# A change to a kernel

A Trainium2 kernel in raw Bass. Each change is traced through the code before it is run; then its result is given, and at the end why.

## The inputs

From the reference program:

~~~python
D_MODEL = 1024
BATCH = 1
SEQ = 512
DEPTH = 1
DEC_BATCH = 8
DEC_SEQ = 4
PAST_LEN = 2048
PAGE_SIZE = 128
HEAD_DIM = 64
ROT_DIM = HEAD_DIM // 4
ROPE_THETA = 500000.0
H_A = 8
KV_A = 2
H_IDX = 8
D_IDX = 64
TOPK_IDX = 256
QBLK_A = 128
H_B = 8
MOBA_BLOCK = 256
TOPK_BLK = 3
QBLK_B = 32
N_GROUPS = 4
EXPERTS_PER_GROUP = 8
N_EXPERTS = N_GROUPS * EXPERTS_PER_GROUP
TOPK_EXPERT = 2
D_EXPERT = 256
MOE_BLK = 128
RMS_EPS = 1e-6
MIX_SPLIT = (H_A * HEAD_DIM, KV_A * HEAD_DIM, KV_A * HEAD_DIM, H_IDX * D_IDX, D_IDX, H_IDX,
             H_B * HEAD_DIM, H_B * HEAD_DIM, H_B * HEAD_DIM, D_MODEL, D_MODEL)
D_IN = sum(MIX_SPLIT)
kernel_name = 'dsa_moba_gated_hier_moe_step'
_drawn_inputs = setup_inputs
def setup_inputs(seed: int = 0) -> dict:
    key = jax.random.key(seed)
    ks = jax.random.split(key, 24)
    n_pages = PAST_LEN // PAGE_SIZE
    n_pool = (DEC_BATCH * n_pages * 5) // 4
    nrm = jax.random.normal
    f32 = jnp.float32
    page_table = jax.random.permutation(ks[7], n_pool)[:DEC_BATCH * n_pages].reshape(DEC_BATCH, n_pages).astype(jnp.int32)
    return {
        'x_prompt': nrm(ks[0], (BATCH, SEQ, D_MODEL), f32),
        'x_sample': nrm(ks[1], (DEC_BATCH, DEC_SEQ, D_MODEL), f32),
        'cache_k_a': nrm(ks[2], (DEPTH, n_pool, PAGE_SIZE, KV_A, HEAD_DIM), f32),
        'cache_v_a': nrm(ks[3], (DEPTH, n_pool, PAGE_SIZE, KV_A, HEAD_DIM), f32),
        'cache_k_idx': nrm(ks[4], (DEPTH, n_pool, PAGE_SIZE, D_IDX), f32),
        'cache_k_b': nrm(ks[5], (DEPTH, n_pool, PAGE_SIZE, H_B, HEAD_DIM), f32),
        'cache_v_b': nrm(ks[6], (DEPTH, n_pool, PAGE_SIZE, H_B, HEAD_DIM), f32),
        'page_table': page_table,
        'w_in': nrm(ks[8], (DEPTH, D_MODEL, D_IN), f32) * D_MODEL ** -0.5,
        'w_br_a': nrm(ks[9], (DEPTH, H_A * HEAD_DIM, D_MODEL), f32) * (H_A * HEAD_DIM) ** -0.5,
        'w_br_b': nrm(ks[10], (DEPTH, H_B * HEAD_DIM, D_MODEL), f32) * (H_B * HEAD_DIM) ** -0.5,
        'w_out': nrm(ks[11], (DEPTH, D_MODEL, D_MODEL), f32) * D_MODEL ** -0.5,
        'g_mix': 1.0 + 0.01 * nrm(ks[12], (DEPTH, D_MODEL), f32),
        'g_ffn': 1.0 + 0.01 * nrm(ks[13], (DEPTH, D_MODEL), f32),
        'w_grp': nrm(ks[14], (DEPTH, D_MODEL, N_GROUPS), f32) * D_MODEL ** -0.5,
        'b_grp': 0.01 * nrm(ks[15], (DEPTH, N_GROUPS), f32),
        'w_exp': nrm(ks[16], (DEPTH, D_MODEL, N_EXPERTS), f32) * D_MODEL ** -0.5,
        'b_exp': 0.01 * nrm(ks[17], (DEPTH, N_EXPERTS), f32),
        'w_e_gate': nrm(ks[18], (DEPTH, N_EXPERTS, D_MODEL, D_EXPERT), f32) * D_MODEL ** -0.5,
        'w_e_up': nrm(ks[19], (DEPTH, N_EXPERTS, D_MODEL, D_EXPERT), f32) * D_MODEL ** -0.5,
        'w_e_down': nrm(ks[20], (DEPTH, N_EXPERTS, D_EXPERT, D_MODEL), f32) * D_EXPERT ** -0.5,
        'g_final': 1.0 + 0.01 * nrm(ks[21], (D_MODEL,), f32),
    }
def setup_inputs(seed=0):
    import zlib
    import numpy as np
    out = dict(_drawn_inputs(seed))
    spreads = {}
    factors = {'b_grp': 27.272, 'b_exp': 4.233, 'g_final': 30.141, 'g_mix': 2.82, 'g_ffn': 3.025}
    for name, (base, spread) in spreads.items():
        noise = np.random.default_rng([zlib.crc32(name.encode()), seed]).standard_normal(out[name].shape)
        drawn = base * np.exp(spread * noise) if base else spread * noise
        out[name] = __import__('jax').numpy.asarray(drawn.astype(out[name].dtype))
    for name, factor in factors.items():
        out[name] = (out[name] * factor).astype(out[name].dtype)
    return out
~~~

## The kernel

This version passes the check below. Parts that the changes do not touch are left out, as marked.

~~~python
from contextlib import ExitStack
import numpy as np
import concourse.bass as bass
from concourse import mybir
F32 = mybir.dt.float32
F32R = mybir.dt.float32r
I32 = mybir.dt.int32
ALU = mybir.AluOpType
ACT = mybir.ActivationFunctionType
AX = mybir.AxisListType
P = 128
D = 1024
KD = D // P
SEQ = 512
TP = SEQ // P
NB, NQ = 8, 4
SR = NB * NQ
TT = TP + 1
# ... lines 19 to 22 left out
SLOT = 8
# ... lines 24 to 26 left out
NCK = PAST // (P * SLOT_B)
POOL = NB * NPG * 5 // 4
NR = 8
HD = 64
ROT = HD // 4
THETA = 500000.0
H = 8
PAIRS = H // 2
KVW = 2 * HD
QW = H * HD
# ... lines 37 to 41 left out
NG, EPG = 4, 8
NE = NG * EPG
# ... lines 44 to 46 left out
IDX_SCALE = H ** -0.5 * HD ** -0.5
# ... lines 48 to 62 left out
def rows_of(t):
    return P if t < TP else SR
def const_pack():
    cols, at = [], {}
    def put(name, a):
        full = np.zeros((P, a.shape[1]), np.float32)
        full[:a.shape[0]] = a
        at[name] = (sum(c.shape[1] for c in cols), a.shape[1])
        cols.append(full)
    i = np.arange(P)
    put("ident", np.eye(P))
# ... lines 74 to 81 left out
    both = [(own + 4 * NQ * g == np.arange(SR)[None, :]) * 1.0 for g in range(2)]
    head = row // NQ % H
    put("gathered", np.concatenate(both, axis=1))
    put("spread", np.tile(np.concatenate([x.T for x in both], axis=1), (P // SR, 1)))
# ... lines 86 to 88 left out
    put("gathered_j", np.concatenate([x * (head % 4 == j)[:, None] for j in range(4) for x in both], axis=1))
    put("head_of", (head[:, None] == np.arange(H)[None, :]) * 1.0)
    put("own_b", (head[:, None] == np.arange(QW)[None, :] // HD) * 1.0)
    put("own_a", (head[:, None] // 4 == np.arange(KVW)[None, :] // HD) * 1.0)
    put("before", (i[:, None] < i[None, :]) * 1.0)
    half = ROT // 2
    inv = np.float32(THETA) ** (-np.arange(half, dtype=np.float32) / np.float32(half))
    pos = np.concatenate([np.arange(SEQ), PAST + np.tile(np.arange(NQ), NB)])
    ang = (pos.astype(np.float32)[:, None] * inv.astype(np.float32)[None, :]).astype(np.float64)
# ... lines 98 to 105 left out
    for_rows = np.concatenate([np.where((x @ seen) > 0, 0.0, MASKED) for x in both], axis=1)
# ... lines 107 to 118 left out
    return np.concatenate(cols, axis=1), at
# ... lines 120 to 122 left out
        self.eng, self.sem, self.n = eng, sem, {}
# ... lines 124 to 134 left out
        sem = ready or self.sem
# ... lines 136 to 147 left out
def build(nc, a, o):
    with ExitStack() as ctx:
        def sb(name, shape, dt=F32):
            return ctx.enter_context(nc.sbuf_tensor(name, shape, dt))
# ... lines 152 to 159 left out
        s.va = sb("va", [SR, KVW])
        s.wi = sb("wi", [P, TT, H])
        s.bank = ctx.enter_context(nc.psum_tensor("bank", [P, 8, 512], F32))
        s.h2 = nc.dram_tensor("h2_rows", (NTOK, D), F32, kind="Internal").ap()
        s.y = nc.dram_tensor("expert_rows", (2 * NTOK, D), F32, kind="Internal").ap()
        s.logit = sb("logit", [P, TT, NG + NE])
        s.w12 = sb("w12", [P, 2, TT])
        s.xp = s.hT[:, :, :].rearrange("p k r -> p (k r)")[:, 0:TP * D].rearrange("p (t d) -> p t d", d=D)
        with ExitStack() as attn:
# ... lines 169 to 173 left out
            with ExitStack() as samp:
# ... lines 175 to 178 left out
                s.kbS, s.vbS = ss("kbS", [P, PAIRS, SR]), ss("vbS", [SR, QW])
                s.ring = ss("ring", [P, NR, SLOT_B * QW])
                with nc.cleanup_on_exit():
                    s.arrived = [nc.alloc_semaphore(f"sm_in{r}") for r in range(NR)]
                    with ExitStack() as qkv:
                        def sq(name, shape, dt=F32):
                            return qkv.enter_context(nc.sbuf_tensor(name, shape, dt))
# ... lines 186 to 193 stand in the diff
                            prompt(nc, s, a)
                    with nc.cleanup_on_exit():
                        sample(nc, s, a)
            s.wo, s.uT = sa("w_o", [P, KD, D]), sa("uT", [P, KD, NTOK])
            s.xs = sa("x_sample", [SR, D])
# ... lines 199 to 214 left out
def sample_sets():
    b, a = [(g, c) for g in range(2) for c in range(NCK)], [(g, f) for g in range(2) for f in range(2)]
    return [(kind, *at) for kind, sets in (("b", b), ("a", a), ("vb", b), ("va", a)) for at in sets]
UNITS = [(*at, u) for at in sample_sets() for u in range(4)]
# ... lines 219 to 222 left out
def gather_unit(pool, s, a, n):
    kind, g, c, u = UNITS[n]
    b = 4 * g + u
    e, wide = (SLOT_B, SLOT_B * QW) if kind in ("b", "vb") else (SLOT, SLOT * KVW)
    index = s.rows_b[:, b * NCK + c:b * NCK + c + 1] if kind in ("b", "vb") else s.rows[:, 2 * b + c:2 * b + c + 1]
    cache = a[("cache_v_" if kind[0] == "v" else "cache_k_") + kind[-1]][0]
    r, _ = place_of(n)
    pool.indirect_dma_start(s.ring[:, r, 0:wide], None, cache.rearrange("g (p e) h d -> (g p) (e h d)", e=e),
                            bass.IndirectOffsetOnAxis(index, 0)).then_inc(s.arrived[r], 16)
def project(nc, s, a, o):
    w_in = a["w_in"][0].rearrange("(k p) n -> p k n", p=P)
    GROUPS = ["kv", "qi", "qa", "kb", "qb", "vb"]
    COLS = {"kv": [(C_KA, 2 * KVW), (C_KI, HD + H)], "qi": [(C_QI, QW)], "qa": [(C_QA, QW)],
            "kb": [(C_KB, QW)], "qb": [(C_QB, QW)], "vb": [(C_VB, QW)]}
    WID = {g: sum(w for _, w in COLS[g]) for g in GROUPS}
    ITEMS = [(g, t) for g in GROUPS for t in range(TT)]
    NNAT = 3
    KI0 = 2 * KVW
# ... lines 241 to 244 left out
    with ExitStack() as ctx:
        def sb(name, shape, dt=F32):
            return ctx.enter_context(nc.sbuf_tensor(name, shape, dt))
        def sem(name):
            return nc.alloc_semaphore(name)
# ... lines 250 to 260 left out
        rt = sb("rt", [P, 2, H, ROT])
# ... lines 262 to 270 left out
        w_used = sem("pj_w_used")
        one_ready, ss_ready, mean_ready, root_ready = (sem("pj_" + n) for n in ("one", "square", "mean", "root"))
        h_ready, hT_done, hT_kept = sem("pj_h_ready"), sem("pj_hT_done"), sem("pj_hT_kept")
        proj_done, nat_ready = sem("pj_proj_done"), sem("pj_nat_ready")
        rot_ready, tr_done, tr_kept = sem("pj_rot_ready"), sem("pj_tr_done"), sem("pj_tr_kept")
# ... lines 276 to 282 stand in the diff
        natural = [n for n, (g, t) in enumerate(ITEMS) if g != "vb"]
        order = {n: i for i, n in enumerate(natural)}
        def n_chunks(g):
            return 3 if g == "kv" else 4
        def nat_stores(upto, ring):
            n = 0
            for i in range(ring, upto, NNAT):
                g, t = ITEMS[natural[i]]
                n += {"kv": 3, "kb": 1 if t < TP else 4}.get(g, 0)
            return 16 * n
        @block.sync
        def _(sp):
            def weights(gi):
                at = 0
                for c, n in COLS[GROUPS[gi]]:
                    sp.dma_start(w[:, gi % 2, :, at:at + n], w_in[:, :, c:c + n]).then_inc(w_in_s[gi % 2], 16)
                    at += n
            def tokens(t):
                sp.dma_start(x[:, t, :], a["x_prompt"][0, t * P:(t + 1) * P, :]).then_inc(x_in[t], 16)
            n_id = AT["ident"][1]
            tokens(0)
            sp.dma_start(s.consts[:, 0:n_id], a["consts"][:, 0:n_id]).then_inc(i_in, 16)
            sp.dma_start(gmix[:, :], a["g_mix"].to_broadcast([P, D])).then_inc(g_in, 16)
# ... lines 306 to 309 left out
            sp.dma_start(x[0:SR, TP, :], a["x_sample"].rearrange("b q d -> (b q) d")).then_inc(x_in[TP], 16)
            sp.dma_start(s.consts[:, n_id:], a["consts"][:, n_id:]).then_inc(c_in, 16)
            weights(1)
            sp.dma_start(table[:, :], a["page_table"].rearrange("b g -> (b g)").unsqueeze(0)
                         .to_broadcast([P, NB * NPG])).then_inc(table_in, 16)
            for gi in range(2, len(GROUPS)):
                sp.wait_ge(w_used, gi - 1)
                weights(gi)
            for n, (g, t) in enumerate(ITEMS):
                if g != "vb":
                    continue
# ... lines 321 to 327 stand in the diff
        def w_arrived(gi):
            return 16 * sum(len(COLS[GROUPS[k]]) for k in range(gi % 2, gi + 1, 2))
# ... lines 330 to 337 stand in the diff
                pool.wait_ge(rot_ready, order[n] + 1)
                i = order[n] % NNAT
                rows = slice(t * P, (t + 1) * P)
                if g == "kv" and t < TP:
                    pool.dma_start(o["k_a_p"][rows, :], nat[:, i, 0:KVW]).then_inc(stored[i], 16)
                    pool.dma_start(o["v_a_p"][rows, :], nat[:, i, KVW:2 * KVW]).then_inc(stored[i], 16)
                    pool.dma_start(o["k_idx_p"][rows, :], nat[:, i, KI0:KI0 + HD]).then_inc(stored[i], 16)
                elif g == "kv":
                    pool.dma_start(o["k_a_s"], nat[0:SR, i, 0:KVW]).then_inc(stored[i], 16)
                    pool.dma_start(o["v_a_s"], nat[SR:2 * SR, i, 0:KVW]).then_inc(stored[i], 16)
                    pool.dma_start(o["k_idx_s"], nat[2 * SR:3 * SR, i, 0:HD]).then_inc(stored[i], 16)
                elif t < TP:
                    pool.dma_start(o["k_b_p"][rows, :], nat[:, i, 0:QW]).then_inc(stored[i], 16)
# ... lines 351 to 357 left out
        def _(act):
# ... lines 359 to 361 left out
            def square(t):
# ... lines 363 to 366 left out
                nc.scalar.activation(junk[0:rows, :], x[0:rows, t, :], ACT.Square,
                                     accum_out=ss[0:rows, t:t + 1]).then_inc(ss_ready, 1)
# ... lines 369 to 372 left out
            def keep_hT(t):
                for c in range(2):
                    act.wait_ge(hT_done, 2 * t + c + 1)
                    nc.scalar.copy(s.hT[:, 4 * c:4 * c + 4, t * P:t * P + rows_of(t)],
                                   bank[:, 6 + c, :].rearrange("p (k r) -> p k r", k=4)[:, :, 0:rows_of(t)])\
                        .then_inc(hT_kept, 1)
            def keep_transposed(n):
                g, t = ITEMS[n]
# ... lines 381 to 383 left out
                if g == "kv":
                    at = P if t < TP else 2 * SR
                    nc.scalar.copy(s.kaT[:, c], tb[:, 0:rows_of(t)])
                    nc.scalar.copy(s.kiT[:, c], tb[:, at:at + rows_of(t)]).then_inc(tr_kept, 1)
                elif t < TP:
                    dst = {"qi": qiT, "qa": s.qaT, "qb": s.qbT, "kb": s.kbT}[g]
                    src = tb.rearrange("p (k r) -> p k r", k=4)
                    if g in ("qa", "qb"):
                        nc.scalar.mul(dst[:, :, c], src, SCALE).then_inc(tr_kept, 1)
                    else:
                        nc.scalar.copy(dst[:, :, c], src).then_inc(tr_kept, 1)
                else:
                    dst = {"qi": s.qiS, "qa": s.qaS, "qb": s.qbS, "kb": s.kbS}[g]
                    nc.scalar.copy(dst[:, :, :], tb[:, 0:P].rearrange("p (k r) -> p k r", k=4)).then_inc(tr_kept, 1)
            def keep_projected(n):
                g, t = ITEMS[n]
# ... lines 400 to 406 stand in the diff
                        last = nc.scalar.copy(s.vbS[:, c * P:(c + 1) * P], src[c * SR:(c + 1) * SR, 0:P])
                    last.then_inc(nat_ready, 1)
                    return
                i = order[n]
                if i >= NNAT:
# ... lines 412 to 415 left out
                if t < TP:
                    dst, src = dst[:, 0:WID[g]], src[:, 0:WID[g]]
                    if g == "qa":
                        dst = dst.rearrange("p (j a d) -> p a j d", a=2, d=HD)
                        src = src.rearrange("p (a j d) -> p a j d", a=2, d=HD)
                    nc.scalar.copy(dst, src).then_inc(nat_ready, 1)
                elif g == "kv":
                    nc.scalar.copy(dst[0:2 * SR, 0:P], src[0:2 * SR, 0:P])
                    nc.scalar.copy(dst[2 * SR:3 * SR, 0:HD + H], src[2 * SR:3 * SR, 0:HD + H]).then_inc(nat_ready, 1)
                else:
                    nc.scalar.copy(dst[:, 0:P], src[:, 0:P]).then_inc(nat_ready, 1)
# ... lines 427 to 438 left out
            for n in range(len(ITEMS)):
# ... lines 440 to 449 left out
            if len(ITEMS) - 1 in order:
                keep_transposed(len(ITEMS) - 1)
        @block.vector
        def _(dve):
            link = Chain(dve, chain_v)
            nc.vector.memset(ss[:, :], 1.0).then_inc(one_ready, 1)
            def normalised(t):
# ... lines 457 to 462 left out
                link(nc.vector.reciprocal(rr[0:rows, t:t + 1], ss[0:rows, t:t + 1]))
# ... lines 464 to 469 left out
            def rotate(b, part, nh, cos, sin):
# ... lines 471 to 473 left out
                cos = cos.unsqueeze(1).to_broadcast([n, nh, ROT])
                sin = sin.unsqueeze(1).to_broadcast([n, nh, ROT])
# ... lines 476 to 479 left out
                nc.vector.tensor_tensor(v[:, :, 0:hf], rc[:, :, 0:hf], rs[:, :, hf:ROT], ALU.subtract)
                return nc.vector.tensor_tensor(v[:, :, hf:ROT], rc[:, :, hf:ROT], rs[:, :, 0:hf], ALU.add)
            def prompt_rows(g, t, b):
                cos, sin = (const(s, n)[:, t * ROT:(t + 1) * ROT] for n in ("cos", "sin"))
                every = slice(0, P)
# ... lines 485 to 491 stand in the diff
                src = b[:, KI0:KI0 + HD].unsqueeze(1).to_broadcast([P, 2, HD])
                link(nc.vector.tensor_copy(b[:, 384:512].rearrange("p (a d) -> p a d", a=2), src), rot_ready)
            def sample_rows(g, b):
                cos, sin = const(s, "cos_s"), const(s, "sin_s")
# ... lines 496 to 500 left out
                link(nc.vector.tensor_scalar(s.wi[0:SR, TP, :], b[ki, HD:HD + H], IDX_SCALE, None, ALU.mult))
# ... lines 502 to 526 left out
            for n, (g, t) in enumerate(ITEMS):
# ... lines 528 to 531 left out
                if n in order:
                    dve.wait_ge(nat_ready, n + 1)
                    b = nat[:, order[n] % NNAT, :]
                    if t < TP:
# ... lines 536 to 540 left out
                if n >= ROUND0:
                    items = len(ITEMS) - ROUND0
# ... lines 543 to 545 left out
            for f, r, suffix, rows in ((tabf, rowf, "", s.rows), (tabf_b, rowf_b, "_b", s.rows_b)):
                n, hp = f.shape[1], f.shape[2]
                mine = const(s, "page_of" + suffix).unsqueeze(1).to_broadcast([P, n, hp])
# ... lines 549 to 555 left out
        def _(pe):
            pe.wait_ge(i_in, 16)
            ident = const(s, "ident")
            def turn_tokens(t):
                rows = rows_of(t)
                pe.wait_ge(h_ready, t + 1)
                for c in range(2):
                    if t >= 1:
                        pe.wait_ge(hT_kept, 2 * t + c - 1)
                    for k in range(4):
                        kk = 4 * c + k
                        last = nc.tensor.transpose(bank[:, 6 + c, k * P:k * P + rows],
                                                   h[0:rows, t % 2, kk * P:(kk + 1) * P], ident[0:rows, 0:rows])
                    last.then_inc(hT_done, 1)
            def transposes(n):
                g, t = ITEMS[n]
                i = order[n]
                pe.wait_ge(rot_ready, i + 1)
                if i >= 2:
                    pe.wait_ge(tr_kept, i - 1)
                b = nat[:, i % NNAT, :]
                out = bank[:, 4 + i % 2, :]
                if t == TP:
                    r = n_chunks(g) * SR
                    last = nc.tensor.transpose(out[:, 0:r], b[0:r, 0:P], ident[0:r, 0:r])
                elif g == "kv":
                    nc.tensor.transpose(out[:, 0:P], b[:, 0:P], ident)
                    last = nc.tensor.transpose(out[:, P:2 * P], b[:, 384:512], ident)
                else:
                    for j in range(PAIRS):
                        last = nc.tensor.transpose(out[:, j * P:(j + 1) * P], b[:, j * P:(j + 1) * P], ident)
                last.then_inc(tr_done, 1)
            def products(n):
                g, t = ITEMS[n]
                gi = GROUPS.index(g)
# ... lines 591 to 594 left out
                if n >= 4:
                    pe.wait_ge(nat_ready, n - 3)
                if t < TP:
# ... lines 598 to 615 left out
            def index_scores(q):
                t, j = IDX[q]
                if q == 0:
                    pe.wait_ge(tr_kept, order[ITEMS.index(("qi", TP - 1))] + 1)
# ... lines 620 to 628 left out
            for n in range(len(ITEMS)):
# ... lines 630 to 636 left out
            if len(ITEMS) - 1 in order:
                transposes(len(ITEMS) - 1)
def topk_round(link, scores, best):
    link(nc_max(link, best, scores))
    link(nc_replace(link, scores, best))
def nc_max(link, best, scores):
    return link.eng.max(best, scores)
# ... lines 644 to 651 stand in the diff
        def sem(name):
            return nc.alloc_semaphore(name)
# ... lines 654 to 660 stand in the diff
        on_ready, oT_done, oT_kept = sem("pr_on_ready"), sem("pr_oT_done"), sem("pr_oT_kept")
        chain_v = sem("pr_vector_chain")
        bank = s.bank
        block = ctx.enter_context(nc.Block())
# ... lines 665 to 670 stand in the diff
            for k in range(NIDX):
                for u in range(4):
                    b, f = 4 * (k // 2) + u, k % 2
                    pool.wait_ge(exp_done, 2 * (4 * k + u + 1))
                    pool.indirect_dma_start(s.ring[:, k, u * SLOT * HD:(u + 1) * SLOT * HD], None, keys,
                                            bass.IndirectOffsetOnAxis(s.rows[:, 2 * b + f:2 * b + f + 1], 0))\
                        .then_inc(s.arrived[k], 16)
            for n in range(NR - NIDX):
                pool.wait_ge(exp_done, 2 * (4 * NIDX + 3 * n + 2))
                gather_unit(pool, s, a, n)
        @block.tensor
        def _(pe):
            ident = const(s, "ident")
            def scores(m):
                _, kind, t, j = ITEMS[m]
                if m >= 2:
                    pe.wait_ge(exp_done, 2 * (m - 1))
                for half in range(2):
                    r = slice(half * HD, half * HD + HD)
                    qT = s.qaT if kind == "a" else s.qbT
                    kT = s.kaT[r, 0:width(t)] if kind == "a" else s.kbT[r, j, 0:width(t)]
                    last = nc.tensor.matmul(bank[:, 2 * (m % 2) + half, 0:width(t)], qT[r, j, t * P:(t + 1) * P], kT,
# ... lines 693 to 704 stand in the diff
                                                   prob[:, m % 3, half, c * P:(c + 1) * P], ident)
                last.then_inc(tr_done, 1)
# ... lines 707 to 724 stand in the diff
            for m in range(n + 3):
                if m < n:
                    scores(m)
                if 1 <= m < n + 1:
# ... lines 729 to 746 stand in the diff
                if m >= 2:
                    act.wait_ge(weighed, m - 1)
                nc.scalar.copy(probT[:, m % 2, :, 0:width(t)], bank[:, 4:6, 0:width(t)]).then_inc(tr_kept, 1)
            def keep_out(g):
                kind, t = GROUPS[g]
                act.wait_ge(oT_done, g + 1)
                nc.scalar.copy((s.oaT if kind == "a" else s.obT)[:, :, t * P:(t + 1) * P],
                               bank[:, 4, :].rearrange("p (j r) -> p j r", j=PAIRS)).then_inc(oT_kept, 1)
            for m in range(n + 3):
                if m < n:
# ... lines 757 to 764 stand in the diff
            def tops(m):
                _, kind, t, _ = ITEMS[m]
                dve.wait_ge(qk_done, m + 1)
                two = bank[:, 2 * (m % 2):2 * (m % 2) + 2, :]
                if kind == "a" and t > 0:
                    w, bias = slice(0, width(t)), s.score[:, t, 0:width(t)]
                else:
                    w, bias = slice(t * P, (t + 1) * P), const(s, "causal")
                bias = bias.unsqueeze(1).to_broadcast([P, 2, w.stop - w.start])
                link(nc.vector.tensor_tensor(two[:, :, w], two[:, :, w], bias, ALU.add))
                if m >= 4:
                    dve.wait_ge(exp_done, 2 * (m - 3))
# ... lines 777 to 795 stand in the diff
    HALF = P * SLOT
    STEPS = [("i", g, f, 0) for g in range(G) for f in range(2)]
    NI = len(STEPS)
    STEPS = [(step,) * 4 for step in STEPS]
    parts = [("b", g, c, j) for g in range(G) for c in range(NCK) for j in range(PAIRS)]
# ... lines 801 to 810 left out
    with ExitStack() as ctx:
        def sb(name, shape, dt=F32):
            return ctx.enter_context(nc.sbuf_tensor(name, shape, dt))
        def sem(name):
            return nc.alloc_semaphore(name)
# ... lines 816 to 821 left out
        wrow = sb("wrow", [P, G, H])
# ... lines 823 to 830 left out
        ntop = sb("ntop_s", [P, 4])
        total = sb("total_s", [P, 4])
        inv = sb("inv_s", [P, 4])
# ... lines 834 to 836 left out
        o = {"b": sb("o_b", [P, G, QW]), "a": sb("o_a", [P, G, KVW])}
# ... lines 838 to 845 left out
        top_done, exp_done, norm_done = sem("sm_top_done"), sem("sm_exp_done"), sem("sm_norm_done")
# ... lines 847 to 849 left out
        bank = s.bank
# ... lines 851 to 854 left out
        def halves(n, h):
            return sum(at <= (n, h) for at in HALVES)
        def last_b(r):
            return NI + PAIRS * (r + 1) + 2
        def pv_before(m):
            return sum(NSET[x] + 1 for x, _ in SOFT[:m])
        def unit_at(kind, g, c, u):
            if kind == "i":
                return 2 * g + c, 64
            return place_of(UNITS.index((kind, g, c, u)))
# ... lines 865 to 874 left out
        def _(pool):
            for n in range(NR - NIDX, len(UNITS)):
                if n < NR:
                    pool.wait_ge(tr_done, 2 * (n - NR + NIDX) + 2)
                else:
                    k0, g0, c0, u0 = UNITS[n - NR]
                    if k0 in "ba":
                        last = max(x for x, st in enumerate(STEPS) if st[u0] and st[u0][0:3] == (k0, g0, c0))
                        pool.wait_ge(tr_done, halves(last, u0 // 2))
                    else:
                        pool.wait_ge(pv_done, pv_before(SOFT.index((k0[1], g0))) + c0 + 1)
                gather_unit(pool, s, a, n)
        @block.tensor
        def _(pe):
            ident = const(s, "ident")
            def turn(n):
                for h in range(2):
# ... lines 892 to 895 left out
                    for u in (2 * h, 2 * h + 1):
                        if not STEPS[n][u]:
                            continue
                        kind, g, c, part = STEPS[n][u]
                        slot, landed = unit_at(kind, g, c, u)
                        if part == 0:
                            pe.wait_ge(arrived[slot], landed)
                        for e in range(4):
                            at = {"b": e * QW + part * P, "a": (4 * part + e) * P, "i": u * SLOT * HD + e * P}[kind]
                            last = nc.tensor.transpose(bank[:, u, e * P:(e + 1) * P], ring[:, slot, at:at + P], ident)
                    last.then_inc(tr_done, 1)
            def scores(n):
                pe.wait_ge(kT_kept, halves(n, 1))
                for u in range(4):
                    if not STEPS[n][u]:
                        continue
                    kind, g, c, part = STEPS[n][u]
                    if kind == "i":
# ... lines 914 to 919 left out
                    elif kind == "b":
# ... lines 921 to 938 left out
            def queries():
                for g in range(G):
                    last = nc.tensor.matmul(bank[:, XB[1], g * H:(g + 1) * H],
                                            const(s, "spread", SR)[:, g * P:(g + 1) * P],
                                            s.wi[0:SR, TP, :], start=True, stop=True)
# ... lines 944 to 968 left out
                nc.tensor.matmul(bank[:, XB[0], 0:1], const(s, "earlier"), counts[:, 1:2], start=False, stop=True)\
# ... lines 970 to 980 left out
            def turn_rows(m, turned):
                x, g = SOFT[m]
                pe.wait_ge(norm_done, m + 1)
                for h in range(2):
# ... lines 985 to 988 left out
                    for k in range(8):
                        at = (8 * h + k) * P
                        last = nc.tensor.transpose(bank[:, 2 * h + k // 4, k % 4 * P:(k % 4 + 1) * P],
                                                   lg[x][:, g, at:at + P], ident)
                    last.then_inc(pT_done, 1)
                pe.wait_ge(pT_kept, 3 * m + 1)
                nc.tensor.transpose(bank[0:SR, 0, 0:P], lg[x][:, g, PAST:COLS], ident).then_inc(pT_done, 1)
            def weigh(m, c):
                x, g = SOFT[m]
                w = QW if x == "b" else KVW
# ... lines 999 to 1056 left out
            for x in "ba":
# ... lines 1058 to 1069 left out
        def _(act):
            def exps(m):
                x, g = SOFT[m]
                act.wait_ge(top_done, m + 1)
                nc.scalar.activation(lg[x][:, g, :], lg[x][:, g, :], ACT.Exp, bias=ntop[:, m:m + 1], scale=SCALE,
                                     accum_out=total[:, m:m + 1]).then_inc(exp_done, 1)
            def keep_a(n):
# ... lines 1077 to 1081 left out
                nc.scalar.copy(lg["a"][:, g, f * HALF + e * 512:f * HALF + e * 512 + 512], bank[:, 6 + r % 2, :])\
                    .then_inc(a_kept, 1)
            def keep_b(r):
                g, c = r // NCK, r % NCK
                act.wait_ge(qk_done, last_b(r) + 1)
                nc.scalar.copy(lg["b"][:, g, c * 512:(c + 1) * 512], bank[:, 6 + r % 2, :]).then_inc(b_kept, 1)
            def keep_turned(m):
# ... lines 1089 to 1092 left out
                for h in range(2):
                    act.wait_ge(pT_done, 3 * m + h + 1)
                    nc.scalar.copy(probT[m][:, 8 * h:8 * h + 8, :].rearrange("p (b e) n -> p b (e n)", b=2),
                                   bank[:, 2 * h:2 * h + 2, :]).then_inc(pT_kept, 1)
                act.wait_ge(pT_done, 3 * m + 3)
                nc.scalar.copy(newT[:, m % 2, :], bank[0:SR, 0, 0:P]).then_inc(pT_kept, 1)
            for n in range(NS):
                if n >= 2:
                    act.wait_ge(qk_done, n - 1)
                for h in range(2):
                    if (n, h) in HALVES:
# ... lines 1104 to 1106 left out
                        nc.scalar.copy(kT[:, n % 2, u, :], bank[:, u, :]).then_inc(kT_kept, 1)
# ... lines 1108 to 1112 left out
                if n - 1 == NI:
                    act.wait_ge(row_done, 1)
                    for dst in (work, seg):
                        nc.scalar.copy(dst[:, 0:512], bank[:, XB[0], :]).then_inc(row_kept, 1)
# ... lines 1117 to 1127 left out
        def _(dve):
# ... lines 1129 to 1142 left out
            hm = const(s, "head_of").unsqueeze(1).to_broadcast([P, G, H])
            link(nc.vector.tensor_tensor(wrow[:, :, :], bank[:, XB[1], 0:G * H].rearrange("p (g h) -> p g h", h=H),
# ... lines 1145 to 1147 left out
            for half in range(2):
                for odd in range(2):
                    dst = q_i[half * HD:(half + 1) * HD, :, :].rearrange("p b (j a q) -> p a b j q", a=2, q=NQ)
                    src = s.qiS[odd * HD:(odd + 1) * HD, :, :].rearrange("p j (b q) -> p b j q", q=NQ)
                    link(nc.vector.tensor_copy(dst[:, odd, :, :, :], src), q_ready if half and odd else None)
# ... lines 1153 to 1160 left out
            for n in range(NI):
                _, g, f, _ = STEPS[n][0]
                dve.wait_ge(qk_done, n + 1)
                for half in range(2):
                    at = f * HALF + half * 512
                    link(nc.vector.tensor_scalar(lg["i"][:, g, at:at + 512], bank[:, 6 + half, :], 0.0, top[:, g:g + 1],
# ... lines 1167 to 1200 left out
            def mask(m):
# ... lines 1202 to 1232 left out
                link(nc.vector.tensor_scalar(ntop[:, m:m + 1], top[:, m:m + 1], -SCALE, None, ALU.mult), top_done)
            def normalise(m):
                x, g = SOFT[m]
                dve.wait_ge(exp_done, m + 1)
                link(nc.vector.reciprocal(inv[:, m:m + 1], total[:, m:m + 1]))
                link(nc.vector.tensor_scalar(lg[x][:, g, :], lg[x][:, g, :], inv[:, m:m + 1], None, ALU.mult), norm_done)
            def outputs(m):
                x, g = SOFT[m]
                w = QW if x == "b" else KVW
# ... lines 1242 to 1251 left out
            normalise(0)
# ... lines 1253 to 1255 left out
            normalise(1)
# ... lines 1257 to 1259 left out
            normalise(2)
            normalise(3)
# ... lines 1262 to 1267 left out
def merge(nc, s, a):
    w_in = a["w_in"][0].rearrange("(k p) n -> p k n", p=P)
    NCH = D // P
    HALF = NTOK // 2
    with ExitStack() as ctx:
        def sb(name, shape, dt=F32):
            return ctx.enter_context(nc.sbuf_tensor(name, shape, dt))
        def sem(name):
            return nc.alloc_semaphore(name)
# ... lines 1277 to 1292 left out
        bank = s.bank
# ... lines 1294 to 1324 left out
        def _(pe):
            for j in range(NCH):
                for i in ORDER[j]:
# ... lines 1328 to 1339 left out
                    for half in range(2):
                        rows = slice(half * HALF, (half + 1) * HALF)
                        out = bank[:, 2 * i + half, 0:HALF]
                        for k in range(KD if i < 2 else PAIRS):
# ... lines 1344 to 1354 left out
                            for c, (l, m) in enumerate(((w_hi, hi), (w_hi, lo), (w_lo, hi))):
# ... lines 1356 to 1359 left out
        def _(act):
            for j in range(NCH):
                if j >= 2:
                    act.wait_ge(u_ready, j - 1)
                for i in range(2):
                    act.wait_ge(prod_done, 4 * j + ORDER[j].index(i) + 1)
# ... lines 1366 to 1368 left out
        def _(dve):
# ... lines 1370 to 1380 left out
            for j in range(NCH):
                if j + 1 < NCH:
                    split_gates(j + 1)
                for i in (0, 1):
                    dve.wait_ge(prod_done, 4 * j + ORDER[j].index(i + 2) + 1)
# ... lines 1386 to 1392 left out
def project_out(nc, s, a):
    with ExitStack() as ctx:
        def sb(name, shape, dt=F32):
            return ctx.enter_context(nc.sbuf_tensor(name, shape, dt))
        def sem(name):
            return nc.alloc_semaphore(name)
# ... lines 1399 to 1413 left out
        bank = s.bank
        @block.sync
        def _(sp):
            sp.dma_start(gf[:, :], a["g_ffn"].to_broadcast([P, D])).then_inc(gf_in, 16)
# ... lines 1418 to 1475 left out
        def _(act):
# ... lines 1477 to 1485 left out
            def keep_logits(t):
                rows = rows_of(t)
                act.wait_ge(log_done, t + 1)
                nc.scalar.copy(s.logit[0:rows, t, :], bank[0:rows, 6 + t % 2, 0:NG + NE]).then_inc(log_kept, 1)
            for t in range(TT):
# ... lines 1491 to 1494 left out
                nc.scalar.activation(junk[0:rows, :], residual_row(s, t), ACT.Square,
                                     accum_out=ss[0:rows, t:t + 1]).then_inc(sq_ready, 1)
# ... lines 1497 to 1532 left out
NGU, NWD = 3, 2
LAST = NE // 2 - 1
KF = DE // P
def gate_up_at(s, p):
    at = p % NGU
# ... lines 1538 to 1556 left out
def experts(nc, s, a):
    PAIR = 2 * BLK
    with ExitStack() as ctx:
        def sb(name, shape, dt=F32):
            return ctx.enter_context(nc.sbuf_tensor(name, shape, dt))
        def sem(name):
            return nc.alloc_semaphore(name)
        bias = sb("router_bias", [P, NG + NE])
# ... lines 1565 to 1573 left out
        both = sb("rt_both", [P, TT, NE])
# ... lines 1575 to 1615 left out
        bank = s.bank
# ... lines 1617 to 1619 left out
        def _(sp):
            sp.dma_start(bias[:, 0:NG], a["b_grp"].to_broadcast([P, NG])).then_inc(bias_in, 16)
            sp.dma_start(bias[:, NG:], a["b_exp"].to_broadcast([P, NE])).then_inc(bias_in, 16)
# ... lines 1623 to 1641 left out
            sp.dma_start(s.g_last, a["g_final"].to_broadcast([P, D])).then_inc(s.g_last_in, 16)
# ... lines 1643 to 1684 left out
            nc.tensor.matmul(bank[:, 0, 0:TT * NE], const(s, "before"), flat, start=True, stop=True)
# ... lines 1686 to 1740 left out
        def _(act):
            act.wait_ge(gsub_ready, 1)
            nc.scalar.activation(gex[:, :, :], gex[:, :, :], ACT.Exp).then_inc(gexp_ready, 1)
            act.wait_ge(gsub_ready, 2)
            nc.scalar.activation(ratio[:, :], ratio[:, :], ACT.Exp).then_inc(gexp_ready, 1)
# ... lines 1746 to 1888 left out
def combine(nc, s, a, o):
    with ExitStack() as ctx:
        def sb(name, shape, dt=F32):
            return ctx.enter_context(nc.sbuf_tensor(name, shape, dt))
        def sem(name):
            return nc.alloc_semaphore(name)
# ... lines 1895 to 1917 left out
        def _(act):
            for t in range(TT):
                act.dma_start(*y_rows(1, t)).then_inc(y_in[1][t], 16)
            for t in range(TT):
# ... lines 1922 to 1925 left out
                nc.scalar.activation(junk[0:rows, :], residual_row(s, t)[0:rows, :], ACT.Square,
                                     accum_out=ss[0:rows, t:t + 1]).then_inc(sq_ready, 1)
# ... lines 1928 to 1991 left out
~~~

## The check

Each version is built for the chip and then run in the instruction-level simulator with its race detector on. The run must end, and the outputs must be finite and agree with the reference within bounds. A version can fail by a data race, a semaphore race, a deadlock, NaN or inf, wrong values, a read of memory that it has not written, or a refusal by the build. The simulator fills memory that was never written with NaN and refuses most reads of bytes that still belong to an earlier tile.

## Change 1, to the kernel above

~~~diff
--- before.py
+++ after.py
@@ -186,8 +186,8 @@
                         s.qaT = sq("qaT", [P, PAIRS, SEQ])
                         s.qbT = sq("qbT", [P, PAIRS, SEQ])
                         s.kbT = sq("kbT", [P, PAIRS, SEQ])
-                        s.vb1 = sq("vb1", [P, TP, H, HD + 1])
-                        s.va1 = sq("va1", [P, TP, 2, HD + 1])
+                        s.vbP = sq("vbP", [P, TP, H, HD])
+                        s.vaP = sq("vaP", [P, TP, 2, HD])
                         s.score = sq("score", [P, TP, SEQ])
                         with nc.cleanup_on_exit():
                             project(nc, s, a, o)
@@ -276,7 +276,6 @@
         stored = [sem(f"pj_stored{i}") for i in range(NNAT)]
         vb_stored = sem("pj_vb_stored")
         idx_done, relu_done, acc_done = sem("pj_idx_done"), sem("pj_relu_done"), sem("pj_acc_done")
-        v1_ready = sem("pj_v1_ready")
         chain_v = sem("pj_vector_chain")
         block = ctx.enter_context(nc.Block())
         bank = s.bank
@@ -321,7 +320,7 @@
                 sp.wait_ge(nat_ready, n + 1)
                 if t < TP:
                     sp.dma_start(o["v_b_p"][t * P:(t + 1) * P, :].rearrange("t (h d) -> t h d", d=HD),
-                                 s.vb1[:, t, :, 0:HD]).then_inc(vb_stored, 16)
+                                 s.vbP[:, t, :, :]).then_inc(vb_stored, 16)
                 else:
                     sp.dma_start(o["v_b_s"], s.vbS[:, :]).then_inc(vb_stored, 16)
             sp.wait_ge(vb_stored, 16 * TT)
@@ -330,8 +329,6 @@
         @block.gpsimd
         def _(pool):
             nc.gpsimd.memset(s.ones[:, :], 1.0)
-            nc.gpsimd.memset(s.vb1[:, :, :, HD:HD + 1], 1.0)
-            nc.gpsimd.memset(s.va1[:, :, :, HD:HD + 1], 1.0)
             for n, (g, t) in enumerate(ITEMS):
                 if g not in ("kv", "kb"):
                     continue
@@ -400,7 +397,7 @@
                 act.wait_ge(proj_done, n + 1)
                 src = bank[:, n % 4, :]
                 if g == "vb" and t < TP:
-                    nc.scalar.copy(s.vb1[:, t, :, 0:HD], src.rearrange("p (h d) -> p h d", d=HD)).then_inc(nat_ready, 1)
+                    nc.scalar.copy(s.vbP[:, t, :, :], src.rearrange("p (h d) -> p h d", d=HD)).then_inc(nat_ready, 1)
                     return
                 if g == "vb":
                     for c in range(4):
@@ -485,7 +482,7 @@
                 if g != "kv":
                     link(rotate(b, every, H, cos, sin), rot_ready)
                     return
-                link(nc.vector.tensor_copy(s.va1[:, t, :, 0:HD], b[:, KVW:2 * KVW].rearrange("p (a d) -> p a d", d=HD)))
+                link(nc.vector.tensor_copy(s.vaP[:, t, :, :], b[:, KVW:2 * KVW].rearrange("p (a d) -> p a d", d=HD)))
                 link(nc.vector.tensor_scalar(s.wi[:, t, :], b[:, KI0 + HD:KI0 + HD + H], IDX_SCALE, None, ALU.mult))
                 link(rotate(b[:, 0:KVW], every, 2, cos, sin))
                 link(rotate(b[:, KI0:KI0 + HD], every, 1, cos, sin))
@@ -644,8 +641,9 @@
 def nc_replace(link, scores, best):
     return link.eng.match_replace(scores, best, scores, PICKED)
 def prompt(nc, s, a):
-    GROUPS = [(kind, t) for t in (3, 2, 1, 0) for kind in "ba"]
-    ITEMS = [(g, kind, t, j) for g, (kind, t) in enumerate(GROUPS) for j in range(PAIRS)]
+    GROUPS = [(kind, t) for both in ((3, 0), (2, 1)) for kind in "ba" for t in both]
+    ITEMS = [(2 * i + q, *GROUPS[2 * i + q], j) for i in range(len(GROUPS) // 2) for j in range(PAIRS) for q in range(2)]
+    ENDS = [max(m for m, item in enumerate(ITEMS) if item[0] == g) for g in range(len(GROUPS))]
     with ExitStack() as ctx:
         def sb(name, shape, dt=F32):
             return ctx.enter_context(nc.sbuf_tensor(name, shape, dt))
@@ -654,7 +652,7 @@
         prob = sb("prob", [P, 3, 2, SEQ])
         probT = sb("probT", [P, 2, 2, SEQ])
         ntop = sb("ntop", [P, 4, 2])
-        inv = sb("inv", [P, 2, PAIRS])
+        sums, inv = sb("sums", [P, 4, 2, PAIRS]), sb("inv", [P, 2, PAIRS])
         on = sb("on", [P, 2, QW])
         qk_done, top_done, exp_done = sem("pr_qk_done"), sem("pr_top_done"), sem("pr_exp_done")
         tr_done, tr_kept, weighed = sem("pr_tr_done"), sem("pr_tr_kept"), sem("pr_weighed")
@@ -665,6 +663,8 @@
         n = len(ITEMS)
         def width(t):
             return (t + 1) * P
+        def ended(m):
+            return sum(end + 3 <= m for end in ENDS)
         @block.gpsimd
         def _(pool):
             keys = a["cache_k_idx"][0].rearrange("g (p e) d -> (g p) (e d)", e=SLOT)
@@ -693,12 +693,12 @@
                                             start=True, stop=True)
                 last.then_inc(qk_done, 1)
             def turn(m):
-                g, _, t, j = ITEMS[m]
+                t = ITEMS[m][2]
                 pe.wait_ge(exp_done, 2 * (m + 1))
                 if m >= 1:
                     pe.wait_ge(tr_kept, m)
-                if g >= 1:
-                    pe.wait_ge(oT_kept, g - 1 if j < 2 else g)
+                if ended(m):
+                    pe.wait_ge(oT_kept, ended(m))
                 for half in range(2):
                     for c in range(t + 1):
                         last = nc.tensor.transpose(bank[:, 4 + half, c * P:(c + 1) * P],
@@ -707,18 +707,19 @@
             def weigh(m):
                 g, kind, t, j = ITEMS[m]
                 pe.wait_ge(tr_kept, m + 1)
-                if j == 0 and g >= 1:
-                    pe.wait_ge(on_ready, g)
+                if j == 0 and g >= 2:
+                    pe.wait_ge(on_ready, g - 1)
                 for half in range(2):
                     for c in range(t + 1):
-                        v = s.va1[:, c, half, :] if kind == "a" else s.vb1[:, c, 2 * j + half, :]
-                        last = nc.tensor.matmul(bank[:, 6 + half, j * (HD + 1):(j + 1) * (HD + 1)],
+                        v = s.vaP[:, c, half, :] if kind == "a" else s.vbP[:, c, 2 * j + half, :]
+                        at = (g % 2 * PAIRS + j) * HD
+                        last = nc.tensor.matmul(bank[:, 6 + half, at:at + HD],
                                                 probT[:, m % 2, half, c * P:(c + 1) * P], v,
                                                 start=(c == 0), stop=(c == t))
                 last.then_inc(weighed, 1)
             def turn_out(g):
                 pe.wait_ge(on_ready, g + 1)
-                pe.wait_ge(tr_kept, min(PAIRS * (g + 1) + 2, n))
+                pe.wait_ge(tr_kept, min(ENDS[g] + 3, n))
                 for j in range(PAIRS):
                     last = nc.tensor.transpose(bank[:, 4, j * P:(j + 1) * P], on[:, g % 2, j * P:(j + 1) * P], ident)
                 last.then_inc(oT_done, 1)
@@ -729,18 +730,19 @@
                     turn(m - 1)
                 if 2 <= m < n + 2:
                     weigh(m - 2)
-                if m >= PAIRS + 2 and (m - 2) % PAIRS == 0:
-                    turn_out((m - 2) // PAIRS - 1)
+                if m - 3 in ENDS:
+                    turn_out(ENDS.index(m - 3))
         @block.scalar
         def _(act):
             def exps(m):
-                _, _, t, _ = ITEMS[m]
+                g, _, t, j = ITEMS[m]
                 for half in range(2):
                     act.wait_ge(top_done, m + 1)
                     if m >= 3:
                         act.wait_ge(tr_done, m - 2)
                     nc.scalar.activation(prob[:, m % 3, half, 0:width(t)], bank[:, 2 * (m % 2) + half, 0:width(t)],
-                                         ACT.Exp, bias=ntop[:, m % 4, half:half + 1]).then_inc(exp_done, 1)
+                                         ACT.Exp, bias=ntop[:, m % 4, half:half + 1],
+                                         accum_out=sums[:, g % 4, half, j:j + 1]).then_inc(exp_done, 1)
             def keep_turned(m):
                 _, _, t, _ = ITEMS[m]
                 act.wait_ge(tr_done, m + 1)
@@ -757,8 +759,8 @@
                     exps(m)
                 if 1 <= m < n + 1:
                     keep_turned(m - 1)
-                if m >= PAIRS + 2 and (m - 2) % PAIRS == 0:
-                    keep_out((m - 2) // PAIRS - 1)
+                if m - 3 in ENDS:
+                    keep_out(ENDS.index(m - 3))
         @block.vector
         def _(dve):
             link = Chain(dve, chain_v)
@@ -777,19 +779,19 @@
                 nc.vector.reduce_max(ntop[:, m % 4, :], two[:, :, 0:width(t)], AX.X, negate=True).then_inc(top_done, 1)
             def normalise(g):
                 kind, t = GROUPS[g]
-                dve.wait_ge(weighed, PAIRS * (g + 1))
+                link(nc.vector.reciprocal(inv[:, :, :], sums[:, g % 4, :, :]))
+                dve.wait_ge(weighed, ENDS[g] + 1)
                 if g >= 2:
                     dve.wait_ge(oT_done, g - 1)
-                o = bank[:, 6:8, 0:PAIRS * (HD + 1)].rearrange("p a (j d) -> p a j d", d=HD + 1)
-                link(nc.vector.reciprocal(inv[:, :, :], o[:, :, :, HD]))
-                nc.vector.tensor_tensor(on[:, g % 2, :].rearrange("p (j a d) -> p a j d", a=2, d=HD), o[:, :, :, 0:HD],
+                o = bank[:, 6:8, g % 2 * QW // 2:(g % 2 + 1) * QW // 2].rearrange("p a (j d) -> p a j d", d=HD)
+                nc.vector.tensor_tensor(on[:, g % 2, :].rearrange("p (j a d) -> p a j d", a=2, d=HD), o,
                                         inv[:, :, :].unsqueeze(3).to_broadcast([P, 2, PAIRS, HD]), ALU.mult)\
                     .then_inc(on_ready, 1)
             for m in range(n + 2):
                 if m < n:
                     tops(m)
-                if m >= PAIRS + 1 and (m - 1) % PAIRS == 0:
-                    normalise((m - 1) // PAIRS - 1)
+                if m - 2 in ENDS:
+                    normalise(ENDS.index(m - 2))
 def sample(nc, s, a):
     COLS = PAST + SR
     G = NB // 4
~~~

### Trace

1. The diff, hunk by hunk.
   - SBUF: `vb1`/`va1` `[.., HD + 1]` become `vbP`/`vaP` `[.., HD]`.
   - `v1_ready` is dropped.
   - The `v_b_p` store reads `s.vbP`.
   - Two gpsimd memsets of the ones column go.
   - The ScalarE copy for `vb` and the VectorE copy for `va` use the new names.
   - `prompt`: new `GROUPS`, `ITEMS`, `ENDS`; new `sums [P,4,2,4]`; `ended(m)`.
   - `turn`: the `oT_kept` wait. `weigh`: the `on_ready` wait, and columns in banks 6 and 7. `turn_out`: the `tr_kept` wait.
   - `exps`: `accum_out` into `sums`. `normalise`: reciprocal of `sums`, moved above the `weighed` wait; columns chosen by `g % 2`.
   - Loop triggers now use `ENDS`.

2. Renamed values. `vbP[:, t]` is written by `nc.scalar.copy(s.vbP[:, t, :, :], ...)`, 8*64 = 512 columns from one bank, then `nat_ready`. The store waits `nat_ready, n + 1`. `vaP[:, t]` gets 128 columns from `b[:, KVW:2 * KVW]`. All TP tiles are covered. The ones column has no remaining printed reader: `weigh` takes 64-wide operands. `v1_ready` has no printed use. This closes.

3. Tables by hand. `GROUPS` = b3, b0, a3, a0, b2, b1, a2, a1. `ITEMS[m]` with m = 8i + 2j + q has g = 2i + q. `ENDS` = 6, 7, 14, 15, 22, 23, 30, 31; n = 32. The eight groups cover every kind and t once.

4. Output columns. `at = (g % 2 * PAIRS + j) * HD`: g even gives 0..255, g odd gives 256..511, ending exactly at one bank. `normalise` slices `g%2*512//2` to `(g%2+1)*512//2`, the same columns. Does `start=(c == 0)` of one group damage another's sums? Each (j, half) accumulation runs c = 0..t without another matmul into its bank in between, and `first_mm` clears bits, not data. Finished sums stay. Closed.

5. Do the waits deadlock? At PE trip 8: `scores(8)`, `turn(7)`, `weigh(6)`, giving `weighed` 7. DVE trip 8: `tops(8)`, `normalise(0)` waits `weighed` 7. PE trip 9: `scores(9)`, `turn(8)`, `weigh(7)`, `turn_out(0)`, which waits `on_ready` 1 and `tr_kept` 9; `keep_turned(8)` supplies 9 on ACT before `keep_out(0)`. PE trip 10: `turn(9)` has `ended(9)` = 1, `oT_kept` 1, met. `weigh(8)` needs `on_ready` 1, and `weigh(9)` at trip 11 needs 2, from DVE trip 9. The tail: `turn_out(7)` at m = 34 needs `tr_kept` 32, inside `range(n + 3)`; `normalise(7)` at m = 33, inside `range(n + 2)`. No cycle.

6. Bank 4 sharing. `turn_out(0)` writes it after `tr_kept` 9, so ACT has finished reading item 8; `turn(9)` waits `oT_kept` 1. Closed for the first case, and the middle one repeats it: `ended(17)` = 3, after `turn_out(2)` at trip 17.

7. Banks 6 and 7 between PE and VectorE. Is `normalise(0)` apart from `weigh(7)`? `normalise(0)` is released by `weighed` 7 and reads banks 6 and 7, columns 0..255. `weigh(7)` is g = 1, j = 3, so `if j == 0 and g >= 2` is not taken; it waits only `tr_kept` 8. The waits ahead of it on PE are `exp_done` 16 and 18 and `tr_kept` 8. `exps(8)` needs `top_done` 9, which DVE gives before `normalise(0)`. Nothing makes `weigh(7)` wait for `on_ready` 1. It writes columns 448..511 of both banks, all quadrants. The Trainium skill's PSUM page says a TensorE write and a VectorE access to one bank and quadrant at once collide even at disjoint columns.

8. The same holds for `weigh(8)`: g = 2, j = 0 waits `on_ready` 1, not 2, while `normalise(1)` reads the odd half. Before the change `on_ready, g` at j = 0 kept PE off both banks until the single live group was read. The pairing removes that bank-level order. This is an unordered bank conflict.

9. New `sums`: who orders the reciprocal behind ACT? It now sits above `dve.wait_ge(weighed, ENDS[g] + 1)`. For g = 0 (DVE trip 8), `tops(8)` has waited `qk_done` 9; `scores(8)` waited `exp_done, 2 * (m - 1)` = 14, so items 0..6 are summed. Ordered. Middle, g = 4, trip 24: `scores(24)` waited 46, items 0..22. Ordered.

10. Last trips. g = 6 has `ENDS[6]` = 30, so `normalise(6)` runs at m = 32, where `if m < n` skips `tops`. The last `tops(31)` waited `qk_done` 32; `scores(31)` waited `exp_done` 60, items 0..29 only, and the direct wait was `2 * (31 - 3)` = 56. `exps(30)` writes `sums[:, 2, half, 3]` and brings `exp_done` to 61 and 62. The reciprocal reads `sums[:, 2, :, :]` with no wait covering those values. `normalise(5)` came earlier at trip 25. The preceding `tops(31)` needs nothing from `exps(30)`. So read and write of the same SBUF bytes are unordered. If the read wins it takes group 2's old sums, finite and wrong.

11. g = 7 at m = 33: `normalise(6)` waited `weighed` 31. `weigh(30)` follows `turn(31)` on PE, which waited `exp_done` 64. So `exps(31)` is behind it. Closed.

12. `sums` rewrite: group g + 4 uses the same slot, at least one whole pair later. `exps(16)` needs `top_done` 17, after DVE trip 8 held `normalise(0)`; later `top_done` increments on the in-order VectorE follow it. Closed. `prob` and `probT` rings keep `tr_done, m - 2` and `weighed, m - 1`; they count items, so the new order does not matter.

13. `inv` is single. `normalise(1)` rewrites it after `tops(9)`, whose operations stand between it and the earlier multiply in the strictly FIFO VectorE queue. The chain's body is left out, so this is not a basis for the verdict.

14. Weighing. Two orders are missing: PE against VectorE in banks 6 and 7 from `weigh(7)` on, and ACT against VectorE on `sums` slot 2 at the end. The bank overlap is met first and depends partly on bank-level checking. The `sums` race is an exact byte overlap, absent from the waits on every schedule. Wrong values could follow from it, but a race detector should report the unordered access first. The forecast is a data race.

Verdict before the run: it fails with a data race (chance of passing: 4 in 100).

### Result

The version failed with a data race.

~~~text
PsumBankConflict: PSUM bank conflict (core 0): PE WRITE(bank) and the earlier DVE READ(bank) both use PSUM bank 6, partitions 0-31, and nothing orders them: the earlier instruction is DVE instruction #307 and engine PE is only synchronized with DVE instructions through #305.
Prior Instruction I-2605 : DVE TensorTensor wait:S[pr_weighed]>=7 out=[dt.float32@on_set:[[1024, 128], [64, 2], [128, 4], [1, 64]]] in=[dt.float32@bank_set+3072:[[4096, 128], [512, 2], [1, 256]], dt.float32@inv_set:[[8, 128], [1, 8], [0, 64]]] op=AluOpType.mult  update:S[pr_on_ready]++1
Current Instruction I-1814 :  PE Matmult wait:S[pr_tr_kept]>=8 out=[dt.float32@bank_set+3520:[[4096, 128], [1, 64]]] in=[dt.float32@vbP_set+384:[[2048, 128], [1, 64]], dt.float32@probT_set+1024:[[2048, 128], [1, 128]]] start_tensor_calc=True stop_tensor_calc=True tile_size=(128, 128) tile_position=(0, 0) 
~~~

## Trying a fix

Step 7 found it: `weigh(7)` is the PE Matmult after `pr_tr_kept`>=8 (bank 6, column 448); `normalise(0)` is DVE #307 after `pr_weighed`>=7. PE knows DVE only through #305. Giving each parity its own bank makes the existing `on_ready` wait sufficient.

~~~diff
--- before.py
+++ after.py
@@ -713,6 +713,6 @@
                     for c in range(t + 1):
                         v = s.vaP[:, c, half, :] if kind == "a" else s.vbP[:, c, 2 * j + half, :]
-                        at = (g % 2 * PAIRS + j) * HD
-                        last = nc.tensor.matmul(bank[:, 6 + half, at:at + HD],
+                        at = (half * PAIRS + j) * HD
+                        last = nc.tensor.matmul(bank[:, 6 + g % 2, at:at + HD],
                                                 probT[:, m % 2, half, c * P:(c + 1) * P], v,
                                                 start=(c == 0), stop=(c == t))
@@ -721,4 +721,6 @@
                 pe.wait_ge(on_ready, g + 1)
                 pe.wait_ge(tr_kept, min(ENDS[g] + 3, n))
+                if g >= 1:
+                    pe.wait_ge(oT_kept, g)
                 for j in range(PAIRS):
                     last = nc.tensor.transpose(bank[:, 4, j * P:(j + 1) * P], on[:, g % 2, j * P:(j + 1) * P], ident)
@@ -780,9 +782,11 @@
             def normalise(g):
                 kind, t = GROUPS[g]
-                link(nc.vector.reciprocal(inv[:, :, :], sums[:, g % 4, :, :]))
+                if g >= 1:
+                    dve.wait_ge(on_ready, g)
                 dve.wait_ge(weighed, ENDS[g] + 1)
                 if g >= 2:
                     dve.wait_ge(oT_done, g - 1)
-                o = bank[:, 6:8, g % 2 * QW // 2:(g % 2 + 1) * QW // 2].rearrange("p a (j d) -> p a j d", d=HD)
+                link(nc.vector.reciprocal(inv[:, :, :], sums[:, g % 4, :, :]))
+                o = bank[:, 6 + g % 2, :].rearrange("p (a j d) -> p a j d", a=2, d=HD)
                 nc.vector.tensor_tensor(on[:, g % 2, :].rearrange("p (j a d) -> p a j d", a=2, d=HD), o,
                                         inv[:, :, :].unsqueeze(3).to_broadcast([P, 2, PAIRS, HD]), ALU.mult)\
~~~

Each group fills 2 * 4 * 64 = 512 columns of its own bank, and its successor there waits `on_ready`. Three tail hazards are closed too: `sums` is read after `weighed`, which covers ACT; `inv` is reused after `on_ready`; `turn_out(7)` waits until `keep_out(6)` has left bank 4. Every added wait counts an earlier event, so no cycle appears. SBUF is unchanged. Left-out code is the main remaining risk. Chance of passing: 90 in 100.

The patched version passed the check.

The pass confirms the patch, a cure rather than a quieter check; it was not run on a chip. Pairing and accumulator sums stay; lost is the reciprocal's start ahead of `weighed`, though only g = 6 lacked that order. The later read of `sums` and the waits for `inv` and in `turn_out` were not tested alone, so their need is not proven by a run. No other printed place needs mending.

## Why change 1 failed

The deciding rule, in the message and in the Trainium skill's PSUM page, is per bank and quadrant, so disjoint columns do not help. Before the change, `on_ready, g` at each group's first item kept PE out of both banks until the earlier group was read. On a chip an overlap in time raises `PSUM_COLLISION` and can corrupt the read.

The trace in hindsight. The forecast was right. Step 7 decided it; its PE waits of 16, 18 and 8 recount correctly. Step 8 adds `weigh(8)` against `normalise(1)`, which also holds by the code.

Step 6 stops at the middle. At the tail no `turn` comes between `turn_out(6)` and `turn_out(7)`, and `tr_kept` 32 and `on_ready` 8 do not cover `keep_out(6)`, which reads bank 4. The patched version adds `oT_kept, g` there.

Step 10 overstates one point: "it takes group 2's old sums". Only the j = 3 entries can be old, since items 24, 26 and 28 are already covered by `exp_done` 60. Its missing order is real by the code, but no run reported it. The patched version reads `sums` after `weighed` 31, which follows `exp_done` 62 on PE.

Step 13 rests on a left-out chain body and tests only `normalise(1)`. At the tail `normalise(7)` follows `normalise(6)` with no `tops` between. The results do not settle whether that is a fault; the patched version waits `on_ready, g` there.

To carry over. When a change lets two accumulation groups be live at once, check that one group's matmuls and any other engine's access to the other group in the same PSUM bank and quadrant are ordered by waits, directly or through other engines, whatever the columns. Where a result moves from PSUM to an accumulator output, also recount its producer's semaphore at the last trips, where the loop guard skips the steps that gave the order.
